# A change to a kernel

A Trainium2 kernel in Tile. Each change is traced through the code before it is run; then its result is given, and at the end why.

## The inputs

From the reference program:

~~~python
D_MODEL = 2048
BATCH = 1
SEQ = 512
DEPTH = 1
SWA_Q_HEADS = 32
SWA_KV_HEADS = 4
SWA_HEAD_DIM = 64
SWA_WINDOW = 128
SWA_BLOCK = 128
ROPE_THETA = 500000.0
ROPE_DIM = SWA_HEAD_DIM // 4
DN_K_HEADS = 16
DN_V_HEADS = 32
DN_HEAD_K = 128
DN_HEAD_V = 128
DN_CONV = 4
DN_CHUNK = 64
EPS = 1e-6
SWA_Q = SWA_Q_HEADS * SWA_HEAD_DIM
SWA_KV = SWA_KV_HEADS * SWA_HEAD_DIM
DN_KEY = DN_K_HEADS * DN_HEAD_K
DN_VAL = DN_V_HEADS * DN_HEAD_V
DN_CONV_CH = 2 * DN_KEY + DN_VAL
IN_SIZES = (SWA_Q, SWA_KV, SWA_KV, SWA_Q, DN_CONV_CH, DN_VAL, DN_V_HEADS, DN_V_HEADS, D_MODEL, D_MODEL)
IN_WIDTH = sum(IN_SIZES)
kernel_name = "hybrid_swa_sink_gated_deltanet_adaln"
_drawn_inputs = setup_inputs
def setup_inputs(seed: int = 0) -> dict:
    key = jax.random.key(seed)
    ks = jax.random.split(key, 20)
    D = D_MODEL
    nrm = jax.random.normal
    x = nrm(ks[0], (BATCH, SEQ, D), jnp.float32)
    c = nrm(ks[1], (BATCH, D), jnp.float32)
    offs = jax.random.randint(ks[2], (BATCH, 1), 0, 4096, dtype=jnp.int32)
    positions = (jnp.arange(SEQ, dtype=jnp.int32)[None, :] + offs).astype(jnp.int32)
    w_ada = nrm(ks[3], (DEPTH, D, 3 * D), jnp.float32) * (0.5 * D ** -0.5)
    b_ada = nrm(ks[4], (DEPTH, 3 * D), jnp.float32) * 0.01
    norm_w = 1.0 + 0.02 * nrm(ks[5], (DEPTH, D), jnp.float32)
    w_in = nrm(ks[6], (DEPTH, D, IN_WIDTH), jnp.float32) * (D ** -0.5)
    q_norm_w = 1.0 + 0.02 * nrm(ks[7], (DEPTH, SWA_HEAD_DIM), jnp.float32)
    k_norm_w = 1.0 + 0.02 * nrm(ks[8], (DEPTH, SWA_HEAD_DIM), jnp.float32)
    sinks = nrm(ks[9], (DEPTH, SWA_Q_HEADS), jnp.float32)
    conv_w = nrm(ks[10], (DEPTH, DN_CONV, DN_CONV_CH), jnp.float32) * 0.5
    a_log = jnp.log(jax.random.uniform(ks[11], (DEPTH, DN_V_HEADS), jnp.float32, 1.0, 16.0))
    dt = jnp.exp(jax.random.uniform(ks[12], (DEPTH, DN_V_HEADS), jnp.float32,
                                    float(np.log(1e-3)), float(np.log(1e-1))))
    dt_bias = dt + jnp.log(-jnp.expm1(-dt))
    dn_norm_w = 1.0 + 0.02 * nrm(ks[13], (DEPTH, DN_HEAD_V), jnp.float32)
    w_o_swa = nrm(ks[14], (DEPTH, SWA_Q, D), jnp.float32) * (SWA_Q ** -0.5)
    w_o_dn = nrm(ks[15], (DEPTH, DN_VAL, D), jnp.float32) * (DN_VAL ** -0.5)
    w_out = nrm(ks[16], (DEPTH, D, D), jnp.float32) * (D ** -0.5)
    return {"x": x, "c": c, "positions": positions, "w_ada": w_ada, "b_ada": b_ada,
            "norm_w": norm_w, "w_in": w_in, "q_norm_w": q_norm_w, "k_norm_w": k_norm_w,
            "sinks": sinks, "conv_w": conv_w, "a_log": a_log, "dt_bias": dt_bias,
            "dn_norm_w": dn_norm_w, "w_o_swa": w_o_swa, "w_o_dn": w_o_dn, "w_out": w_out}
def setup_inputs(seed=0):
    import zlib
    import numpy as np
    out = dict(_drawn_inputs(seed))
    spreads = {}
    factors = {'b_ada': 8.0,
     'norm_w': 8.0,
     'q_norm_w': 8.0,
     'k_norm_w': 8.0,
     'sinks': 8.0,
     'a_log': 2.78,
     'dn_norm_w': 8.0}
    for name, (base, spread) in spreads.items():
        noise = np.random.default_rng([zlib.crc32(name.encode()), seed]).standard_normal(out[name].shape)
        drawn = base * np.exp(spread * noise) if base else spread * noise
        out[name] = __import__('jax').numpy.asarray(drawn.astype(out[name].dtype))
    for name, factor in factors.items():
        out[name] = (out[name] * factor).astype(out[name].dtype)
    return out
~~~

## The kernel

This version passes the check below. Parts that the changes do not touch are left out, as marked.

~~~python
import math
from contextlib import ExitStack, contextmanager, nullcontext
import concourse.bass as bass
import concourse.tile as tile
from concourse import mybir
F32 = mybir.dt.float32
F32R = mybir.dt.float32r
I32 = mybir.dt.int32
AF = mybir.ActivationFunctionType
ALU = mybir.AluOpType
AX = mybir.AxisListType
PSUM = bass.MemoryType.PSUM
DRAM = bass.MemoryType.DRAM
P = 128
T = 512
D = 2048
KT = D // P
NTB = T // P
EPS = 1e-6
KH = 16
VH = 32
QH = 32
HD = 64
NEG = -1e30
TWO_PI_HI = 6.28125
TWO_PI_MID = 0.0019350051879882812
# ... lines 27 to 32 stand in the diff
    def __init__(self, tc, a, out, dbg=None, stop=None):
        self.tc = tc
        self.nc = tc.nc
        self.a = a
        self.out = out
        self.dbg = dbg or {}
        self.stop = stop
    def dump(self, name, ap):
        if name in self.dbg:
            self.nc.sync.dma_start(out=self.dbg[name], in_=ap)
    def split(self, hi, lo, src):
        self.nc.scalar.copy(out=hi, in_=src)
        self.nc.vector.tensor_tensor(out=lo, in0=src, in1=hi.bitcast(F32), op=ALU.subtract)
    def rsqrt(self, pool, x, n, tag, bufs=None):
        nc = self.nc
        yi = pool.tile([P, n], I32, tag=tag + "y", name=tag + "y", bufs=bufs)
        t = pool.tile([P, n], F32, tag=tag + "t", name=tag + "t", bufs=bufs)
        nc.vector.tensor_scalar(out=yi, in0=x.bitcast(I32), scalar1=-0.5, scalar2=MAGIC, op0=ALU.mult, op1=ALU.add)
        y = yi.bitcast(F32)
        for _ in range(3):
            nc.vector.scalar_tensor_tensor(out=t, in0=y, scalar=-0.5, in1=y, op0=ALU.mult, op1=ALU.mult)
            nc.vector.tensor_tensor(out=t, in0=t, in1=x, op=ALU.mult)
# ... lines 55 to 61 stand in the diff
        return entry
    def beside(self, gen, rate=1.0, queue="dn"):
        self.side.setdefault(queue, []).append([gen, rate, 0.0])
# ... lines 65 to 74 stand in the diff
                e[2] += e[1]
                while e in self.slow and e[2] >= e[3]:
                    e[2] -= e[3]
                    self.step_slow(e)
        for q in list(self.side.values()):
            if not q:
                continue
            q[0][2] += q[0][1]
            while q and q[0][2] >= 1.0:
                q[0][2] -= 1.0
                if next(q[0][0], True):
                    q.pop(0)
    @contextmanager
    def behind(self):
        n, last = len(self.nc.cur_bb.bb.instructions), self.last_mm
        yield
        for i in self.nc.cur_bb.bb.instructions[n:]:
            self.tc.add_manual_dep(
                i, last.name, mybir.DependencyInfo(mybir.DependencyClass.NoSync, mybir.DependencyReason.DATA),
                reason="behind",
            )
    def in_turn(self, op):
        if self.turn is not None:
            self.tc.add_manual_dep(
                op.ins, self.turn, mybir.DependencyInfo(mybir.DependencyClass.NoSync, mybir.DependencyReason.DATA),
# ... lines 100 to 108 stand in the diff
        try:
            e[3] = next(e[0])
        except StopIteration:
            self.slow.remove(e)
    def drain_live(self):
# ... lines 114 to 120 stand in the diff
            self.step_slow(e)
    def launch(self, f):
        f()
        yield
    def drain(self, queue):
        for gen, _, _ in self.side.get(queue, []):
            for _ in gen:
                pass
        self.side[queue] = []
    def mixed(self):
        order = [("k", g) for g in range(NST, 8)]
        mb = iter(range(NFIRST, KT))
        for g in range(8, KH):
            order.append(("k", g))
            order += [("mb", next(mb)) for _ in range(1 + g % 2)]
        return order + [("mb", j) for j in mb]
    def plan(self):
        a, jobs = self.a, []
        wi = lambda name, t: jobs.append((name, a["w_ch"][t]))
        jobs += [(f"st{u}", a["w_st"][u]) for u in range(KT // 2)]
        for j in range(NFIRST):
            wi(f"mb{j}", 96 + j)
        for kind, j in self.mixed():
            wi(f"{kind}{j}", (16 if kind == "k" else 96) + j)
        ma = lambda r: [wi(f"ma{j}", 146 + j) for j in r]
        ma(range(0, 3))
        for g in range(KH):
            wi(f"q{g}", g)
            for e in (2 * g, 2 * g + 1):
                wi(f"v{e}", 32 + e)
            for e in (2 * g, 2 * g + 1):
                wi(f"z{e}", 64 + e)
        ma(range(3, 5))
        ma(range(5, 7))
        for m, (name, _, w) in enumerate(self.od_order()):
            src = a["w_od"][w] if w else self.od_d[name]
            jobs += [(f"od{m}_{b}", src[b]) for b in range(8)]
        ma(range(7, 9))
        for t in range(2):
            wi(f"ak{t}", 128 + t)
        for n in range(4):
            for j in range(4):
                wi(f"aq{4 * n + j}", 112 + 4 * n + j)
            for j in range(4):
                wi(f"ag{4 * n + j}", 130 + 4 * n + j)
        ma(range(9, 16))
        jobs += [(f"os{j}", a["w_os"][j]) for j in range(KT)]
        self.jobs = jobs
    def prime(self):
        self.job_load = self.half_split = self.half_used = 0
        self.raws, self.halves, self.due = {}, {}, []
        self.raw_in, self.wmore = {}, None
        for _ in range(2):
            self.load_job()
    def load_job(self):
        j = self.job_load
        pool = self.wmore if sum(p is self.wraw for p in self.raw_in.values()) == 2 else self.wraw
        if j < len(self.jobs) and pool:
            src = self.jobs[j][1]
            raw = pool.tile([P, 2048], F32, tag="raw", name="raw")
            self.raw_in[j] = pool
            self.nc.sync.dma_start(out=raw[:, : src.shape[-1]], in_=src)
            self.raws[j] = raw
            self.job_load += 1
    def split_half(self):
        n = self.half_split
        j = n // 2
        if j < len(self.jobs):
            w = self.jobs[j][1].shape[-1] // 2
            raw = self.raws[j]
            hi = self.whl.tile([P, 1024], F32R, tag="whi", name="whi")
            lo = self.whl.tile([P, 1024], F32R, tag="wlo", name="wlo")
            self.split(hi[:, :w], lo[:, :w], raw[:, (n % 2) * w : (n % 2 + 1) * w])
            self.halves[n] = (hi, lo)
            self.half_split += 1
            if n % 2:
                del self.raws[j], self.raw_in[j]
                self.due.append(self.load_job)
    def half(self, name):
        n = self.half_used
        assert self.jobs[n // 2][0] == name, (self.jobs[n // 2][0], name)
        while self.half_split <= n:
            self.split_half()
        return self.halves.pop(n)
    def half_done(self):
        self.half_used += 1
        self.due.append(self.split_half)
    def weight_tick(self):
        due, self.due = self.due, []
        for f in due:
            f()
    def mm3(self, ps, w, x, first, last):
        nc = self.nc
        (wh, wl), (xh, xl) = w, x
        nc.tensor.matmul(ps, lhsT=wh, rhs=xh, start=first, stop=False)
        nc.tensor.matmul(ps, lhsT=wh, rhs=xl, start=False, stop=False)
        self.last_mm = nc.tensor.matmul(ps, lhsT=wl, rhs=xh, start=False, stop=last).ins
    def channel_tile(self, name, xh=None, xl=None):
        xh, xl = (self.hh, self.hl) if xh is None else (xh, xl)
        ps = self.pmm.tile([P, T], F32, tag="mm", name="mm")
        for kt in range(KT):
            if kt % 8 == 0:
                hi, lo = self.half(name)
            s = slice((kt % 8) * P, (kt % 8) * P + P)
            self.mm3(ps, (hi[:, s], lo[:, s]), (xh[:, kt, :], xl[:, kt, :]), kt == 0, kt == KT - 1)
            if kt % 2:
                self.pump()
            if kt % 8 == 7:
                self.half_done()
        return ps
    def merge_gate(self, name, j, dst):
        ps = self.channel_tile(f"{name}{j}")
        th = self.gwk.tile([P, T], F32, tag="mth", name="mth")
        self.nc.scalar.activation(th, ps, AF.Tanh, scale=0.5)
        def store():
            self.nc.sync.dma_start(out=dst[j], in_=th)
            yield
# ... lines 238 to 244 stand in the diff
            self.const = es.enter_context(tc.tile_pool(name="const", bufs=1))
            self.dram = es.enter_context(tc.tile_pool(name="scratch", bufs=1, space=DRAM))
            self.dnc_es = ExitStack()
            self.dnc = self.dnc_es.enter_context(tc.tile_pool(name="dnc", bufs=1, side="right"))
            self.v_d = self.dram.tile([2, P, T], F32, name="v_d")
            self.hpool = es.enter_context(tc.tile_pool(name="h", bufs=1))
            hh = self.hh = self.hpool.tile([P, KT, T], F32R, name="hh")
            hl = self.hl = self.hpool.tile([P, KT, T], F32R, name="hl")
            self.wraw = es.enter_context(tc.tile_pool(name="wraw", bufs=2, reuse_waits="tile"))
            self.whl = es.enter_context(tc.tile_pool(name="whl", bufs=3, reuse_waits="tile"))
            self.side, self.live, self.slow = {}, [], []
            self.hold, self.keep_order, self.turn = 0, False, None
            self.od_d = {n: self.dram.tile([8, P, 2048], F32, name=f"od_{n}") for n in ("m7", "m5", "m6", "m4")}
            self.plan()
            self.psc_es = ExitStack()
            self.psc = self.psc_es.enter_context(tc.tile_pool(name="psc", bufs=4, space=PSUM, reuse_waits="tile"))
            with ExitStack() as st:
                self.startup(st)
            if self.stop == "startup":
                return
            self.ma_d = self.dram.tile([KT, P, T], F32, name="ma_d")
            self.mb_d = self.dram.tile([KT, P, T], F32, name="mb_d")
            self.ao_d = self.dram.tile([KT, P, T], F32, name="ao_d")
            self.yb_d = self.dram.tile([KT, P, T], F32, name="yb_d")
            self.gate_d = self.dram.tile([D], F32, name="gate_d")
            self.deltanet()
            self.psc_es.close()
            self.dnc_es.close()
            if self.stop == "deltanet":
                return
            self.y_d = self.dram.tile([KT, P, T], F32, name="y_d")
            self.branch_b()
            if self.stop == "branch_b":
                return
            self.attention()
            if self.stop == "attention":
                return
            self.finish()
    def consts(self):
        nc, a, const = self.nc, self.a, self.const
        def load(name, shape, src, dt=F32):
            t = const.tile(shape, dt, name=name)
            nc.sync.dma_start(out=t, in_=src)
            return t
        self.cT = load("cT", [P, KT], a["c"])
        self.ident = load("ident", [P, P], a["k_ident"])
        yield
        self.ones = const.tile([P, P], F32, name="ones")
        nc.vector.memset(self.ones, 1.0)
        self.b_ada = load("b_adaT", [P, 48], a["b_ada"])
        self.norm_w = load("norm_wT", [P, KT], a["norm_w"])
        yield
        self.convh = self.dnc.tile([P, 64, 4], F32, name="convh")
        nc.sync.dma_start(out=self.convh, in_=a["conv_w"])
        nc.vector.tensor_scalar(out=self.convh, in0=self.convh, scalar1=0.5, scalar2=None, op0=ALU.mult)
        self.dnw = load("dnw", [P, 1], a["dn_norm_w"])
        self.dnwh = const.tile([P, 1], F32, name="dnwh")
        nc.vector.tensor_scalar(out=self.dnwh, in0=self.dnw, scalar1=0.5, scalar2=None, op0=ALU.mult)
        yield
    def startup(self, st):
        tc, nc, a, const = self.tc, self.nc, self.a, self.const
        sp = st.enter_context(tc.tile_pool(name="st1", bufs=1, reuse_waits="tile"))
        s2 = st.enter_context(tc.tile_pool(name="st2", bufs=2, reuse_waits="tile"))
        pa = st.enter_context(tc.tile_pool(name="st_acc", bufs=1, space=PSUM, reuse_waits="tile"))
        acc, loads = {}, {}
        def load_ada(kt):
            for j in range(2):
                wa = s2.tile([P, D], F32, tag="wa", name="wa", bufs=6)
                nc.sync.dma_start(out=wa, in_=a["w_ada_ss"][kt, j])
                loads[kt, j] = wa
        consts = self.consts()
        next(consts)
        xts = []
        for tb in range(NTB):
            xt = s2.tile([P, D], F32, tag="wa", name="xt", bufs=6)
            nc.sync.dma_start(out=xt, in_=a["x"][tb * P : (tb + 1) * P, :])
            xts.append(xt)
# ... lines 322 to 326 left out
        self.sc = const.tile([P, KT], F32, name="silu_c")
        nc.vector.scalar_tensor_tensor(out=self.sc, in0=th, scalar=1.0, in1=ch, op0=ALU.add, op1=ALU.mult)
# ... lines 329 to 334 left out
        nc.vector.tensor_copy(out=scr, in_=self.sc.unsqueeze(2).to_broadcast([P, KT, 32]))
        scb = sp.tile([P, D], F32, name="silu_cb")
        for q in range(4):
            ps = self.psc.tile([P, 4, P], F32, tag="sc", name="cbp")
            for c in range(4):
                w = self.sc[:, 4 * q + c : 4 * q + c + 1].to_broadcast([P, P])
                nc.tensor.matmul(ps[:, c, :], lhsT=w, rhs=self.ident, start=True, stop=True)
# ... lines 342 to 392 left out
        for tb in range(NTB):
# ... lines 394 to 400 left out
            nc.vector.tensor_scalar(out=dg, in0=self.ident, scalar1=r, scalar2=None, op0=ALU.mult)
            for q in range(4):
                i = n % 7
                ps = pa.tile([P, 4, P], F32, tag=f"x{i}", name="xtp") if i < 3 else self.psc.tile([P, 4, P], F32, tag="sc", name="xtp")
                for c in range(4):
                    nc.tensor.matmul(ps[:, c, :], lhsT=xt[:, (4 * q + c) * P : (4 * q + c + 1) * P], rhs=dg, start=True, stop=True)
                dst = xnT[:, 4 * q : 4 * q + 4, tb * P : (tb + 1) * P]
                if q % 2:
                    nc.vector.tensor_copy(out=dst, in_=ps)
                else:
                    nc.scalar.copy(out=dst, in_=ps)
# ... lines 412 to 423 left out
        self.acc_k = [self.psc.tile([P, T], F32, tag="sc", name=f"k{n}") for n in range(NST)]
# ... lines 425 to 446 left out
    def gates(self, sp):
        nc, a, dnc = self.nc, self.a, self.dnc
        pt = self.ptp
        bd = sp.tile([P, NTB, 2 * VH], F32, name="bd")
        S = [P, NTB, VH]
        self.sums = sp.tile([P, 4, P], F32, name="sums")
# ... lines 453 to 458 left out
        pb = pt.tile([P, NTB, 2 * VH], F32, tag="tp", name="pb")
        for c in range(NTB):
            nc.tensor.transpose(pb[:, c, :], self.ba[:, c * P : (c + 1) * P], self.ident[: 2 * VH, : 2 * VH])
# ... lines 462 to 487 left out
        pg = pt.tile([P, 4, P], F32, tag="tp", name="pg")
# ... lines 489 to 507 left out
        for src, dst in ((G, self.g_rows), (EG, self.eg_rows), (beta, self.b_rows)):
            yield 1
            pr = pt.tile([VH, T], F32, tag="tp", name="pr")
            for c in range(NTB):
                nc.tensor.transpose(pr[:, c * P : (c + 1) * P], src[:, c, :], self.ident)
            rows = sp.tile([VH, T], F32, tag="rows", name="rows", bufs=2)
            nc.vector.tensor_copy(out=rows, in_=pr)
            nc.sync.dma_start(out=dst, in_=rows)
# ... lines 516 to 532 left out
    def deltanet(self):
# ... lines 534 to 543 left out
        with ExitStack() as ps:
            self.pmm = ps.enter_context(tc.tile_pool(name="pmm", bufs=2, space=PSUM, reuse_waits="tile"))
            self.ptp = ps.enter_context(tc.tile_pool(name="ptp", bufs=2, space=PSUM, reuse_waits="tile"))
# ... lines 547 to 579 left out
            with ExitStack() as sb:
                wk = sb.enter_context(tc.tile_pool(name="dnB", bufs=2, reuse_waits="tile"))
                self.tt = []
                for n in range(4):
                    t = wk.tile([P, NTB, P], F32, tag=f"tt{n}", name=f"tt{n}", bufs=1)
                    nc.gpsimd.memset(t[HD:P, :, 0:HD], 0.0)
                    self.tt.append(t)
                self.wmore = sb.enter_context(tc.tile_pool(name="wmore", bufs=1, reuse_waits="tile"))
                self.load_job()
                for g in range(KH):
# ... lines 590 to 593 left out
                    if g == 8:
                        self.drain_slow(s1)
                        es1.close()
                        late = ps.enter_context(tc.tile_pool(name="late", bufs=1, side="right", reuse_waits="tile"))
                        self.beside(self.ordered(self.gate(late)), 0.125, "gate")
# ... lines 599 to 606 left out
    def ordered(self, gen):
        for _ in range(1000):
            with self.behind():
                if next(gen, self) is self:
# ... lines 611 to 645 left out
    def keys(self, wk, g, ps):
# ... lines 647 to 650 left out
        pt = self.ptp.tile([P, T], F32, tag="tp", name="ptk")
        self.transpose4(pt, lambda c: y[:, c * P : (c + 1) * P])
        ss = self.sumsq(wk, pt)
# ... lines 654 to 660 left out
        for c in range(NTB):
            nc.scalar.activation(k[:, c, :], pt[:, c * P : (c + 1) * P], AF.Copy, scale=rk[:, c : c + 1])
# ... lines 663 to 665 left out
        pt = self.ptp.tile([P, T], F32, tag="tp", name="ptkT")
        self.transpose4(pt, lambda c: k[:, c, :])
        nc.sync.dma_start(out=self.k_d[g], in_=k.rearrange("p c d -> p (c d)"))
        kT = wk.tile([P, T], F32, tag="kT", name="kT")
        nc.scalar.copy(out=kT, in_=pt)
        yield 2
        pk = self.ptp.tile([P, NTB, P], F32, tag="tp", name="pkk")
# ... lines 673 to 689 left out
        self.keys_done.append(g)
    def sumsq(self, wk, pt):
        ss = wk.tile([P, NTB], F32, tag="ss", name="ss")
        for c in range(NTB):
            junk = wk.tile([P, P], F32, tag="junk", name="junk", bufs=1)
            self.nc.scalar.activation(junk, pt[:, c * P : (c + 1) * P], AF.Square, accum_out=ss[:, c : c + 1])
# ... lines 696 to 730 left out
        while b not in self.solve_in:
            yield 1.0
        A, bet = self.solve_in[b]
        nb = wk.tile([P, HD], F32, tag=f"nbet{b}", name="nbet", bufs=1)
        eng.tensor_scalar(out=nb, in0=bet, scalar1=-1.0, scalar2=None, op0=ALU.mult)
        for q in range(4):
            s = slice(q * 16, (q + 1) * 16)
            eng.tensor_tensor(out=A[:, s], in0=A[:, s], in1=nb.unsqueeze(1).to_broadcast([P, 16, HD]), op=ALU.mult)
            yield 1.2
        eng.memset(A.rearrange("u j i -> u (j i)")[:, 0 : HD * HD : HD + 1], 1.0)
        for m in range(1, HD - 1):
            n = HD - 1 - m
            yield 0.1 + 0.00115 * m * n
            tmp = wk.tile([P, 1024], F32, tag=f"atmp{b}", name="atmp", bufs=1)
            t = tmp[:, : m * n].rearrange("p (j i) -> p j i", j=m)
            eng.tensor_tensor(
                out=t,
                in0=A[:, m : m + 1, m + 1 :].to_broadcast([P, m, n]),
                in1=A[:, :m, m : m + 1].to_broadcast([P, m, n]),
                op=ALU.mult,
            )
            yield 0.1 + 0.00115 * m * n
            eng.tensor_tensor(out=A[:, :m, m + 1 :], in0=A[:, :m, m + 1 :], in1=t, op=ALU.add)
        rows = self.ta_d[b].rearrange("h c i j -> (h c) (i j)")
        tmp = wk.tile([P, 1024], F32, tag=f"atmp{b}", name="atmp", bufs=1)
        for q in range(8):
            t = tmp[:HD, q % 2 * 512 : q % 2 * 512 + 512]
            nc.scalar.copy(
                out=t.rearrange("p (i j) -> p i j", j=HD), in_=A[:HD, :, q * 8 : (q + 1) * 8].rearrange("u j i -> u i j")
            )
            yield 1.0
            nc.sync.dma_start(out=rows[:, q * 512 : (q + 1) * 512], in_=t)
        for q in range(4):
            yield 1.2
            s = slice(q * 16, (q + 1) * 16)
            eng.tensor_tensor(out=A[:, s], in0=A[:, s], in1=bet[:, s].unsqueeze(2).to_broadcast([P, 16, HD]), op=ALU.mult)
            if q % 2 == 0:
                continue
            yield 1.5
            s = slice((q - 1) * 16, (q + 1) * 16)
            for k2 in range(2):
                u = slice(k2 * HD, (k2 + 1) * HD)
                nc.sync.dma_start(
                    out=self.ts_d[b, k2].rearrange("h c j i -> (h c) j i")[:, s], in_=A[u, s]
                )
    def heads(self, wk, g):
        st = {"z": []}
        self.go(self.queries(wk, g, self.channel_tile(f"q{g}"), st), 0)
        for e in range(2):
            self.go(self.values(wk, g, e, self.channel_tile(f"v{2 * g + e}"), st), 0)
        for e in range(2):
            self.go(self.zgate(wk, self.channel_tile(f"z{2 * g + e}"), st), 0)
    def zgate(self, wk, ps, st):
        nc = self.nc
        zh = wk.tile([P, T], F32, tag="z", name="zh", bufs=2)
        nc.scalar.activation(zh, ps, AF.Copy, scale=self.dnwh)
        th = wk.tile([P, T], F32, tag="th", name="zth")
        nc.scalar.activation(th, ps, AF.Tanh, scale=0.5)
        yield 1
        nc.vector.scalar_tensor_tensor(out=zh, in0=th, scalar=1.0, in1=zh, op0=ALU.add, op1=ALU.mult)
        st["z"].append(zh)
    def values(self, wk, g, e, ps, st):
        nc = self.nc
        y = wk.tile([P, T], F32, tag="y", name="yv", bufs=3)
        yield from self.conv(wk, ps, 32 + 2 * g + e, y)
        yield 2
        pt = self.ptp.tile([P, T], F32, tag="tp", name="ptv")
        self.transpose4(pt, lambda c: y[:, c * P : (c + 1) * P])
        vt = wk.tile([P, NTB, P], F32, tag="vt", name="vt", bufs=3)
        nc.scalar.copy(out=vt.rearrange("p c d -> p (c d)"), in_=pt)
        st[f"v{e}"] = vt
    def queries(self, wk, g, ps, st):
        nc = self.nc
        sl = lambda c: slice(c * P, (c + 1) * P)
        q = wk.tile([P, T], F32, tag="y", name="yq", bufs=3)
        yield from self.conv(wk, ps, g, q)
# ... lines 807 to 813 stand in the diff
        yield 3
        epsq = wk.tile([P, NTB], F32, tag="epsq", name="epsq")
        nc.vector.tensor_scalar(out=epsq, in0=ss, scalar1=EPS, scalar2=EPS * P, op0=ALU.add, op1=ALU.mult)
        yield 1
        for e in range(2):
            self.decay_mask(M[e], 2 * g + e)
        ta = wk.tile([P, NTB, HD], F32, tag="ta", name="ta", bufs=1)
        lab = wk.tile([P, NTB, HD], F32, tag="lab", name="lab", bufs=1)
        ts1 = wk.tile([P, NTB, HD], F32, tag="ts1", name="ts1", bufs=1)
        qd, TT = [], []
        for e in range(2):
            h = 2 * g + e
            qe = wk.tile([P, NTB, P], F32, tag="qe", name="qe", bufs=2)
            nc.sync.dma_start(out=qe.rearrange("p c i -> p (c i)"), in_=self.eg_rows[h].partition_broadcast(P))
            qd.append(qe)
            b, hl = h // 16, h % 16
            t = self.tt[h % 4]
            for k2 in range(2):
                s = slice(k2 * HD, (k2 + 1) * HD)
                nc.sync.dma_start(out=t[s, :, s], in_=self.ts_d[b, k2, hl].rearrange("c j i -> j c i"))
            s = slice(e * HD, (e + 1) * HD)
            nc.sync.dma_start(out=ta[s], in_=self.ta_d[b, hl].rearrange("c i j -> i c j"))
            nc.sync.dma_start(out=lab[s], in_=self.lab_d[h])
            if e:
                nc.sync.dma_start(out=ts1[0:HD], in_=self.ts_d[b, 1, hl].rearrange("c j i -> j c i"))
            TT.append(t)
        yield 3
        for e in range(2):
            nc.scalar.activation(M[e], M[e], AF.Exp)
        k = wk.tile([P, NTB, P], F32, tag="k", name="k")
        nc.sync.dma_start(out=k.rearrange("p c d -> p (c d)"), in_=self.k_d[g])
        yield 1
# ... lines 846 to 852 stand in the diff
        for e in range(2):
            nc.vector.tensor_tensor(out=M[e], in0=pqk, in1=M[e], op=ALU.mult)
        yield 2
        py = self.ptp.tile([P, NTB, HD], F32, tag="tp", name="py")
        own = [slice(0, HD), slice(HD, P)]
        for c in range(NTB):
            for e in range(2):
# ... lines 860 to 867 stand in the diff
        for e in range(2):
            nc.vector.tensor_tensor(
                out=TT[e][0:HD, :, HD:P],
                in0=pu[e][0:HD],
                in1=self.neg_beta[0:HD, :, 2 * g + e].unsqueeze(2).to_broadcast([HD, NTB, HD]),
                op=ALU.mult,
            )
        yield 2
        while "v1" not in st:
            yield 1
        yield 2
        yield from self.scan(wk, g, k, kT, TT, qd, M, epsq, st)
    def scan(self, wk, g, k, kT, TT, qd, M, epsq, st):
        nc = self.nc
        sl = lambda c: slice(c * P, (c + 1) * P)
        v = [st["v0"], st["v1"]]
        osb = wk.tile([P, 2, NTB, P], F32, tag="osb", name="osb", bufs=1)
        osq = wk.tile([P, 2, NTB], F32, tag="osq", name="osq")
        S = None
        for c in range(NTB):
            if c:
                pp = self.psc.tile([P, 2, P], F32, tag="sc", name="pp")
                nc.tensor.matmul(pp, lhsT=kT[:, sl(c)], rhs=S, start=True, stop=True)
                r = wk.tile([P, 2, P], F32, tag="r", name="r", bufs=1)
                for e in range(2):
                    nc.vector.scalar_tensor_tensor(
                        out=r[:, e, :], in0=pp[:, e, :], scalar=self.neg_eg[:, c, 2 * g + e : 2 * g + e + 1],
                        in1=v[e][:, c, :], op0=ALU.mult, op1=ALU.add,
                    )
                yield 2
            pv = self.psc.tile([P, 2, P], F32, tag="sc", name="pv")
            for e in range(2):
                nc.tensor.matmul(pv[:, e, :], lhsT=TT[e][:, c, :], rhs=r[:, e, :] if c else v[e][:, c, :], start=True, stop=True)
            vn = wk.tile([P, 2, P], F32, tag="vn", name="vn", bufs=2)
            nc.scalar.copy(out=vn, in_=pv)
            yield 1
            if c < NTB - 1:
                vs = wk.tile([P, 2, P], F32, tag="vs", name="vs", bufs=1)
                for e in range(2):
                    nc.vector.tensor_scalar(
                        out=vs[:, e, :], in0=vn[:, e, :], scalar1=self.kd[:, c, 2 * g + e : 2 * g + e + 1],
                        scalar2=None, op0=ALU.mult,
                    )
            yield 1
            po = self.psc.tile([P, 2, P], F32, tag="sc", name="po")
            if c < NTB - 1:
                pd = self.psc.tile([P, 2, P], F32, tag="sc", name="pd")
                nc.tensor.matmul(pd, lhsT=k[:, c, :], rhs=vs, start=True, stop=True)
# ... lines 916 to 922 stand in the diff
                nc.scalar.activation(junk, po[:, e, :], AF.Square, accum_out=osq[:, e, c : c + 1])
            if c < NTB - 1:
                Sn = wk.tile([P, 2, P], F32, tag="S", name="S", bufs=2)
                if c == 0:
                    nc.vector.tensor_copy(out=Sn, in_=pd)
                else:
                    for e in range(2):
                        nc.vector.scalar_tensor_tensor(
                            out=Sn[:, e, :], in0=S[:, e, :], scalar=self.egl[:, c, 2 * g + e : 2 * g + e + 1],
                            in1=pd[:, e, :], op0=ALU.mult, op1=ALU.add,
                        )
                S = Sn
                yield 2
        yield 2
        z = st["z"]
        while len(z) < 2:
            yield 1
        self.hold = 6
        ms = wk.tile([P, 2, NTB], F32, tag="ms", name="ms")
        for e in range(2):
            nc.vector.scalar_tensor_tensor(
                out=ms[:, e, :], in0=osq[:, e, :], scalar=1.0 / P, in1=epsq, op0=ALU.mult, op1=ALU.add
            )
        ro = self.rsqrt(wk, ms.rearrange("p e c -> p (e c)"), 2 * NTB, "ro")
        yield 1
        for e in range(2):
            of = osb[:, e]
            nc.vector.tensor_tensor(
# ... lines 951 to 960 stand in the diff
        nc = self.nc
        TT, STT = nc.vector.tensor_tensor, nc.vector.scalar_tensor_tensor
        lo, hi = slice(0, 256), slice(256, 512)
        TT(out=s[:, 0], in0=z[0][:, hi], in1=z[1][:, hi], op=ALU.subtract)
        STT(out=s[:, 1], in0=s[:, 0], scalar=-1.0, in1=z[0][:, lo], op0=ALU.mult, op1=ALU.subtract)
        TT(out=s[:, 2], in0=z[0][:, lo], in1=z[0][:, hi], op=ALU.add)
        STT(out=s[:, 3], in0=s[:, 1], scalar=-1.0, in1=z[1][:, lo], op0=ALU.mult, op1=ALU.subtract)
        yield 4
        for q, src in ((slice(0, 1), z[0][:, lo].unsqueeze(1)), (slice(1, 3), z[1].rearrange("p (q t) -> p q t", q=2)), (slice(3, 7), s)):
            nc.sync.dma_start(out=self.oq_d[q, g // 2].rearrange("q p k t -> p q k t")[:, :, g % 2, :], in_=src)
    def branch_b(self):
        tc, nc, a = self.tc, self.nc, self.a
        with ExitStack() as es:
            self.pmm = es.enter_context(tc.tile_pool(name="pmmb", bufs=6, space=PSUM, reuse_waits="tile"))
            self.ptp = es.enter_context(tc.tile_pool(name="ptpb", bufs=2, space=PSUM, reuse_waits="tile"))
            wk = es.enter_context(tc.tile_pool(name="bwk", bufs=2, reuse_waits="tile"))
            self.gwk = es.enter_context(tc.tile_pool(name="gwkb", bufs=1, reuse_waits="tile"))
            k1 = wk.tile([P, 2, 2, T], F32, name="k1", bufs=1)
            k5 = wk.tile([P, 2, 2, T], F32, name="k5", bufs=1)
            order = self.od_order()
            raws, parts, c = {}, {}, {}
            def load(u):
                if u < 56:
                    raws[u] = wk.tile([P, 2, 256], F32, tag="oraw", name="oraw", bufs=4)
                    nc.sync.dma_start(out=raws[u], in_=self.oq_d[order[u // 8][1], u % 8])
            def split(u):
                if u < 56:
                    parts[u] = [wk.tile([P, 2, 256], F32R, tag="o" + x, name="o" + x, bufs=8) for x in "hl"]
                    self.split(*parts[u], raws.pop(u))
                    load(u + 4)
            def evict(name, n, t, ps):
                TT = nc.vector.tensor_tensor
                u1, u5 = k1[:, n, t], k5[:, n, t]
                if name in ("m1", "m5"):
                    nc.scalar.copy(out=u1 if name == "m1" else u5, in_=ps)
                    return
                if name == "m6":
                    TT(out=u1, in0=ps, in1=u1, op=ALU.add)
                    TT(out=u5, in0=u1, in1=u5, op=ALU.add)
                    return
                r = c[t] = wk.tile([P, T], F32, tag="c", name="c", bufs=6)
                if name == "m2":
                    TT(out=r, in0=ps, in1=u1, op=ALU.add)
                elif name == "m7":
                    TT(out=u1, in0=ps, in1=u1, op=ALU.add)
                    TT(out=r, in0=ps, in1=u5, op=ALU.add)
                elif name == "m4":
                    TT(out=r, in0=ps, in1=u1, op=ALU.subtract)
                else:
                    nc.vector.scalar_tensor_tensor(out=r, in0=ps, scalar=-1.0, in1=u5, op0=ALU.mult, op1=ALU.subtract)
                if t:
                    half, side = {"m2": (0, 0), "m7": (1, 1), "m4": (1, 0), "m3": (0, 1)}[name]
                    self.go(self.od_store(wk, half, 8 * side + 4 * n, (c[0], c[1])), 2)
            for u in range(4):
                load(u)
            for j in range(3):
                for u in (2 * j, 2 * j + 1):
                    split(u)
                if j < 2:
                    self.merge_gate("ma", 5 + j, self.ma_d)
            for m, (name, _, _) in enumerate(order):
                ps = {}
                for kt in range(KT):
                    u = 8 * m + kt // 2
                    if kt % 2 == 0:
                        split(u + 6)
                    oh, ol = parts[u]
                    hi, lo = self.half(f"od{m}_{kt // 2}")
                    for n in range(2):
                        w = slice(n * T, n * T + T)
                        for t in range(2):
                            if kt == 0:
                                ps[n, t] = self.pmm.tile([P, T], F32, tag="mm", name="od")
                            x = (oh[:, kt % 2, t * P : t * P + P], ol[:, kt % 2, t * P : t * P + P])
                            self.mm3(ps[n, t], x, (hi[:, w], lo[:, w]), kt == 0, kt == KT - 1)
# ... lines 1036 to 1044 left out
    def od_store(self, wk, half, j, c):
# ... lines 1046 to 1048 left out
        for q in range(2):
            t = wk.tile([P, 2, 256], F32, tag="bth", name="bth", bufs=3)
            nc.sync.dma_start(out=t, in_=self.mb_d[j + 2 * q : j + 2 * q + 2].rearrange("j p t -> p j t")[:, :, tsl])
            mb.append(t)
        yield 4
        for q in range(2):
            pt = self.ptp.tile([P, 2, 256], F32, tag="tp", name="pty")
            for i in range(2):
                for t in range(2):
                    s = slice((2 * q + i) * P, (2 * q + i) * P + P)
                    nc.tensor.transpose(pt[:, i, t * P : t * P + P], c[t][:, s], self.ident)
            yield 1
            y = wk.tile([P, 2, 256], F32, tag="yb", name="yb", bufs=3)
            nc.vector.scalar_tensor_tensor(out=y, in0=mb[q], scalar=1.0, in1=pt, op0=ALU.add, op1=ALU.mult)
# ... lines 1063 to 1106 left out
    def attention(self):
        tc, nc, a = self.tc, self.nc, self.a
        with ExitStack() as es:
            self.pmm = es.enter_context(tc.tile_pool(name="pmma", bufs=2, space=PSUM, reuse_waits="tile"))
            self.ptp = es.enter_context(tc.tile_pool(name="ptpa", bufs=2, space=PSUM, reuse_waits="tile"))
            self.psS = es.enter_context(tc.tile_pool(name="pS", bufs=3, space=PSUM, reuse_waits="tile"))
            self.gwk = es.enter_context(tc.tile_pool(name="gwka", bufs=1, reuse_waits="tile"))
            self.psO = es.enter_context(tc.tile_pool(name="pO", bufs=1, space=PSUM, reuse_waits="tile"))
# ... lines 1115 to 1121 left out
            for i in range(2):
                t = keep.tile([P, T], F32, name=f"partner{i}")
                nc.gpsimd.memset(t, 0.0)
                self.partner.append(t)
# ... lines 1126 to 1154 left out
    def value_tokens(self, t, i):
        pt = self.ptp.tile([P, NTB, P], F32, tag="tp", name="ptva")
        for c in range(NTB):
            self.nc.tensor.transpose(pt[:, c, :], t[:, c * P : (c + 1) * P], self.ident)
        self.nc.vector.tensor_copy(out=self.vtok_a[:, :, i * P : (i + 1) * P], in_=pt)
        yield
    def key_pair(self, rwk, t, ps, blk, kw, kd):
# ... lines 1162 to 1167 left out
        pss = self.ptp.tile([P, T], F32, tag="tp", name="kss")
# ... lines 1169 to 1179 left out
    def group(self, wk, kd, n, blk, mask, sink, qw):
        nc = self.nc
        qs, sqs = [], []
        for p in range(4):
# ... lines 1184 to 1189 left out
            sqs.append(sq)
            qs.append(q)
# ... lines 1192 to 1198 left out
    def out_gate(self, wk, ps, sg, done):
# ... lines 1200 to 1205 left out
        done.append(1)
    def scales(self, wk, sqs, blk, rs):
        nc = self.nc
        pt = self.ptp.tile([P, T], F32, tag="tp", name="qss")
        for c in range(NTB):
            sl = slice(c * P, (c + 1) * P)
            for p in range(4):
                nc.tensor.matmul(pt[32 * p : 32 * p + 32, sl], lhsT=blk[:, 48:80], rhs=sqs[p][:, sl], start=True, stop=True)
        sb = wk.tile([P, T], F32, tag="th", name="ssb", bufs=1)
        nc.vector.tensor_copy(out=sb, in_=pt)
        yield 2
        pt = self.ptp.tile([P, NTB, P], F32, tag="tp", name="pss")
        for c in range(NTB):
            nc.tensor.transpose(pt[:, c, :], sb[:, c * P : (c + 1) * P], self.ident)
        ss = wk.tile([P, NTB, 8], F32, tag="ss", name="ss")
        nc.vector.tensor_scalar(
            out=ss.rearrange("p c (q e) -> p c q e", e=2), in0=pt.rearrange("p c (q r) -> p c q r", r=32)[:, :, :, 0:32:16],
# ... lines 1223 to 1225 left out
    def attend(self, wk, kd, n, mask, sink, qs, rs, sg, done):
        nc = self.nc
        ao = wk.tile([P, 4, T], F32, tag="ao", name="ao", bufs=1)
        for i in range(NTB):
# ... lines 1230 to 1235 left out
            for pp in range(2):
                tl = []
                for e in range(2):
                    ps = self.psS.tile([P, 2, 2 * P], F32, tag="S", name="S")
                    t = wk.tile([P, 2, 2 * P], F32, tag="sm", name="sm", bufs=5)
                    tl.append((ps, t))
# ... lines 1242 to 1280 left out
            for kb in kbs:
                for e in range(2):
                    pt = self.ptp.tile([P, T], F32, tag="tp", name="pP")
                    self.transpose4(pt, lambda p: sm[2 * p + e][:, kb * P : (kb + 1) * P])
                    pT = wk.tile([P, T], F32, tag="pT", name="pT", bufs=4)
                    if e:
                        nc.scalar.copy(out=pT, in_=pt)
                    else:
                        nc.vector.tensor_copy(out=pT, in_=pt)
                    pTs[e, kb] = pT
                yield 2
            po = self.psO.tile([P, 4, P], F32, tag="O", name="O")
            for p in range(4):
                for kb in kbs:
                    for e in range(2):
                        nc.tensor.matmul(
                            po[e * HD : (e + 1) * HD, p, :],
# ... lines 1298 to 1302 left out
            nc.vector.tensor_tensor(out=ao[:, :, isl], in0=po, in1=sg[:, :, isl], op=ALU.mult)
# ... lines 1304 to 1372 left out
    def out_load(self):
        j = self.wnext
        if j < 28:
            n, m, i = j // 14, j // 2 % 7, j % 2
            name, _, q = self.out_order()[m]
# ... lines 1378 to 1382 left out
    def output(self, es, wk, A):
# ... lines 1384 to 1398 left out
        for _ in range(2):
# ... lines 1400 to 1406 left out
        def columns(n, c, t, src, sign, x=None):
            csl = slice(c * 1024 + n * T, c * 1024 + n * T + T)
            nc.vector.scalar_tensor_tensor(out=src, in0=src, scalar=sign, in1=gt[:, c, :], op0=ALU.mult, op1=ALU.mult)
            dst = self.out[t * P : (t + 1) * P, csl]
            if x is None:
                nc.gpsimd.dma_start(out=dst, in_=src, accum_op=ALU.add)
            else:
                nc.vector.tensor_tensor(out=src, in0=src, in1=x, op=ALU.add)
                nc.sync.dma_start(out=dst, in_=src)
# ... lines 1416 to 1452 left out
        for i, (n, m, p) in enumerate(items):
            name, s, _ = order[m]
# ... lines 1455 to 1472 left out
            if p == 3:
                todo.append((n, name))
        for f in todo:
            evict(*f)
    def gate(self, wk):
# ... lines 1478 to 1485 left out
        for i in range(2 * KT):
            yield
            s = self.sc[:, i // 2 : i // 2 + 1]
# ... lines 1489 to 1495 left out
        for c in range(4):
# ... lines 1497 to 1499 left out
            ps = self.ptp.tile([P, T], F32, tag="tp", name="pgate")
# ... lines 1501 to 1577 left out
~~~

## The check

Each version is built for the chip and then run in the instruction-level simulator with its race detector on. The run must end, and the outputs must be finite and agree with the reference within bounds. A version can fail by a data race, a semaphore race, a deadlock, NaN or inf, wrong values, a read of memory that it has not written, or a refusal by the build. The simulator fills memory that was never written with NaN and refuses most reads of bytes that still belong to an earlier tile. Tile gives a tile its slot at its first write; tiles of one tag take their slots in the order in which the code first writes them, while other ready work may be reordered; a deadlock over slots is found when the kernel is built. The race detector takes semaphore waits and drains, with what follows from them, as order. Queue order serves between TensorE's matmuls and transposes, except in the row-tile case below; on another engine it does not order a compute instruction's write after an earlier compute instruction's read, whatever the distance. It also counts as data races, when nothing orders them, two engines on one PSUM bank and 32-partition quadrant, reads included; two matmuls from different row tiles of one tiling mode into one bank and quadrant; and two Pool instructions in which different Q7 cores both read or both write the same 16 partitions, the cores being counted from each operand's start partition. A wait on an engine's compute instruction covers its earlier compute instructions. Most reads of SBUF or PSUM bytes last written under another tensor's name are refused, padding included.

## Change 1, to the kernel above

~~~diff
--- before.py
+++ after.py
@@ -27,6 +27,7 @@
 TWO_PI_LO = 3.0199159819567e-07
 MAGIC = float(0x5F3759DF)
 NST = 4
+JOIN = 100
 NFIRST = 3
 STW = 320 + NST * P
 class Layer:
@@ -55,7 +56,7 @@
             self.chain = nc.vector.scalar_tensor_tensor(out=y, in0=t, scalar=1.5, in1=y, op0=ALU.add, op1=ALU.mult)
         return y
     def go(self, gen, delay=1):
-        self.live.append([gen, delay])
+        self.live.append([gen, delay, 0])
     def paced(self, gen, budget):
         entry = [gen, budget, 0.0, 0.0]
         self.slow.append(entry)
@@ -65,10 +66,17 @@
     def pump(self):
         self.weight_tick()
         with self.behind() if self.keep_order else nullcontext():
+            self.small = None
+            late = [e for e in self.live if e[2]]
             for e in list(self.live):
-                e[1] -= 1
-                if e[1] <= 0:
-                    self.step(e)
+                if e not in late:
+                    e[1] -= 1
+                    if e[1] <= 0:
+                        self.step(e)
+            for e in late:
+                e[2] -= 1
+                if self.small or not e[2]:
+                    self.step_joined(e)
         held, self.hold = self.hold > 0, max(self.hold - 1, 0)
         with self.behind():
             for e in [] if held else list(self.slow):
@@ -100,9 +108,20 @@
                 reason="in turn",
             )
         self.turn = op.ins.name
+    def step_joined(self, e):
+        n, first = len(self.nc.cur_bb.bb.instructions), self.small
+        self.step(e)
+        for i in self.nc.cur_bb.bb.instructions[n:] if first else []:
+            if i.engine == mybir.EngineType.PE:
+                self.tc.add_manual_dep(
+                    i, first, mybir.DependencyInfo(mybir.DependencyClass.NoSync, mybir.DependencyReason.DATA), reason="join"
+                )
     def step(self, e):
+        e[2] = 0
         try:
             e[1] = next(e[0]) or 1
+            if e[1] >= JOIN:
+                e[1], e[2] = 1, e[1] - JOIN + 1
         except StopIteration:
             self.live.remove(e)
     def step_slow(self, e):
@@ -114,7 +133,7 @@
         while self.live:
             for e in list(self.live):
                 e[1] -= 1
-                if e[1] <= 0:
+                if e[1] <= 0 or e[2]:
                     self.step(e)
     def drain_slow(self, e):
         while e in self.slow:
@@ -238,7 +257,7 @@
         self.go(store(), 2)
     def transpose4(self, dst, src_cols):
         for c in range(4):
-            self.nc.tensor.transpose(dst[:, c * P : (c + 1) * P], src_cols(c), self.ident)
+            self.small = self.nc.tensor.transpose(dst[:, c * P : (c + 1) * P], src_cols(c), self.ident).ins.name
     def build(self):
         tc, nc, a = self.tc, self.nc, self.a
         with ExitStack() as es:
@@ -807,7 +826,8 @@
         M = [self.decay_load(wk, 2 * g + e) for e in range(2)]
         kT = wk.tile([P, T], F32, tag="kT", name="kT")
         nc.sync.dma_start(out=kT, in_=self.kT_d[g])
-        yield 2
+        yield 1
+        yield JOIN + 1
         pt = self.ptp.tile([P, T], F32, tag="tp", name="ptq")
         self.transpose4(pt, lambda c: q[:, sl(c)])
         ss = self.sumsq(wk, pt)
@@ -846,7 +866,7 @@
         for e in range(2):
             qf = qd[e].rearrange("p c i -> p (c i)")
             self.in_turn(nc.gpsimd.tensor_tensor(out=qf, in0=qf, in1=q, op=ALU.mult))
-        yield 1
+        yield JOIN + 4
         pqk = self.ptp.tile([P, NTB, P], F32, tag="tp", name="pqk")
         for c in range(NTB):
             nc.tensor.matmul(pqk[:, c, :], lhsT=kT[:, sl(c)], rhs=q[:, sl(c)], start=True, stop=True)
@@ -860,8 +880,9 @@
                 nc.tensor.matmul(py[own[1 - e], c, :], lhsT=lab[own[e], c, :], rhs=ta[own[e], c, :], start=True, stop=True)
         Y = wk.tile([P, NTB, HD], F32, tag="Y", name="Y", bufs=1)
         nc.vector.tensor_copy(out=Y, in_=py)
-        yield 2
-        pu = [self.ptp.tile([P, NTB, HD], F32, tag="tp", name="pu") for _ in range(2)]
+        yield 1
+        yield JOIN + 3
+        pu = [pool.tile([P, NTB, HD], F32, tag=tag, name="pu") for pool, tag in ((self.ptp, "tp"), (self.psc, "sc"))]
         for c in range(NTB):
             nc.tensor.matmul(pu[0][0:HD, c, :], lhsT=Y[HD:P, c, :], rhs=TT[0][HD:P, c, HD:P], start=True, stop=True)
             nc.tensor.matmul(pu[1][0:HD, c, :], lhsT=Y[0:HD, c, :], rhs=ts1[0:HD, c, :], start=True, stop=True)
@@ -916,7 +937,8 @@
             for e in range(2):
                 if c:
                     nc.tensor.matmul(po[:, e, :], lhsT=qd[e][:, c, :], rhs=S[:, e, :], start=True, stop=False)
-                nc.tensor.matmul(po[:, e, :], lhsT=M[e][:, c, :], rhs=vn[:, e, :], start=c == 0, stop=True)
+                m = nc.tensor.matmul(po[:, e, :], lhsT=M[e][:, c, :], rhs=vn[:, e, :], start=c == 0, stop=True)
+                self.small = m.ins.name
             nc.scalar.copy(out=osb[:, :, c, :], in_=po)
             for e in range(2):
                 junk = wk.tile([P, P], F32, tag="junk", name="junk", bufs=1)
@@ -951,10 +973,11 @@
                 out=of, in0=of, in1=ro[:, e * NTB : (e + 1) * NTB].unsqueeze(2).to_broadcast([P, NTB, P]), op=ALU.mult
             )
         yield 2
+        pts = [self.ptp.tile([P, T], F32, tag="tp", name="pto") for _ in range(2)]
         for e in range(2):
-            pt = self.ptp.tile([P, T], F32, tag="tp", name="pto")
-            self.transpose4(pt, lambda c: osb[:, e, c, :])
-            nc.vector.tensor_tensor(out=z[e], in0=pt, in1=z[e], op=ALU.mult)
+            self.transpose4(pts[e], lambda c: osb[:, e, c, :])
+        for e in range(2):
+            nc.vector.tensor_tensor(out=z[e], in0=pts[e], in1=z[e], op=ALU.mult)
             yield 1
         yield from self.head_sums(g, z, osb.rearrange("p e c i -> p (e c i)").rearrange("p (q t) -> p q t", q=4))
     def head_sums(self, g, z, s):
~~~

### Trace

1. Hunks in order.
- `JOIN = 100`: a constant.
- `go`: a live entry gains a third field `e[2]`, starting at 0.
- `pump`: resets `self.small`; entries with `e[2]` set are stepped after the others, through `step_joined`.
- `step_joined` and `step`: NoSync edges on TensorE instructions; a yield of 100 or more sets `e[2]`.
- `drain_live`: steps an entry at once if `e[2]` is set.
- `transpose4`: records the last transpose's name.
- `queries`: `ptq` (tag "tp"), `pqk` ("tp") and `pu` are now traced behind join yields.
- `pu[1]` moves from `ptp` tag "tp" (bufs 2) to `psc` tag "sc" (bufs 4).
- `scan`: the last `po` matmul's name is recorded.
- `scan` tail: both `pto` tiles ("tp") are transposed before either is read.

2. The counter. `yield JOIN + 1` gives `e[1], e[2] = 1, 2`. The next pump finds the entry in `late` and lowers `e[2]` to 1. It steps only if `self.small` is set; otherwise the pump after lowers it to 0 and steps. `JOIN + 4` gives 5 and `JOIN + 3` gives 4, so the delay is at most 5 pumps. `step` opens with `e[2] = 0`, so the field is cleared on every step. All other printed yields of live generators are at most 4 and stay under `JOIN`. Every generator still advances.

3. `if e not in late` compares lists by value. The first element is a generator object, distinct per entry, so no entry is mistaken for another. An entry that gains `e[2]` during the first loop is not in `late`, which was built earlier, so nothing is stepped twice in one pump.

4. Is `self.small` read before it exists? It is read only in the `late` loop and in `step_joined`, both reached after `self.small = None` in `pump`. `drain_live` calls `step`, which does not read it. `.ins` and `.name` are taken from builder results in `mm3`, `behind` and `in_turn`. The edge takes an instruction and a name, the form `in_turn` uses.

5. Can a join edge form a cycle? `first` is captured before `self.step(e)`, so it names an instruction traced earlier in the same pump. Each edge points from a later-traced instruction to an earlier one, as data edges do. Edges alone are acyclic. With `first` None the loop runs over an empty list.

6. Slots of "tp", 2 in number. A cycle needs a tile whose reader waits on a third "tp" tile's write. Holds that last across a yield in `queries`:
- `ptq`: four transposes, then `sumsq` reads it in the same step.
- `pqk`: written, and `tensor_tensor(out=M[e], in0=pqk, ...)` follows; any yield between them lies in lines not printed.
- `py`: copied into `Y` in the same step.
- `pu[0]`: read in the same step as far as printed.
None of these readers needs a later "tp" tile, so each slot frees without outside help.

7. The `pts` hunk takes both "tp" slots. Trace order: `pts[0]` written, `pts[1]` written, `z[0]` multiply reads `pts[0]`, `yield 1`, `z[1]` multiply reads `pts[1]`, `yield 1`. Between the two reads another generator may trace a tile X of "tp". X needs the slot of `pts[0]`, whose reader is already traced and needs only `z[0]` and `pts[0]`. A second tile X2 in that pump needs either the slot of `pts[1]` or the slot of X. The reader of `pts[1]` needs `z[1]`, ready since `while len(z) < 2`, and `pts[1]`; it has no data edge to X2. If X2's VectorE reader were fixed ahead of it on the queue the cycle would close, but other ready work may be reordered, and X's slot frees once its own reader runs. Under `keep_order`, `behind` only ties instructions to the earlier `last_mm`. An earlier holder such as `pqk` delays `pts[1]` until its readers run, and those need `M[e]` only. No certain cycle.

8. The lambda `lambda c: osb[:, e, c, :]` is called inside `transpose4` during the same trip of `e`, so `pts[0]` takes head 0 and `pts[1]` head 1. `head_sums` reuses `osb` as scratch after both transposes, with tracked write-after-read edges. The values match the old loop.

9. `pu[1]` in "sc". Size: 4 × 64 × 4 B = 1024 B per partition, padded to one bank; the tag already holds `[P, T]` fp32 tiles of 2048 B. Banks in `deltanet`: psc 4 + pmm 2 + ptp 2 = 8, unchanged. `psc_es.close()` comes after `self.deltanet()`, so the pool is open. `acc_k` held all 4 "sc" slots in startup; its consumption is in lines left out, and `scan` already draws `pv` from this tag straight after the `pu` step.

10. Row tiles. `pu[0]` matmuls read partitions 64 to 127 and `pu[1]` matmuls read 0 to 63, both writing partitions 0 to 63. The Trainium skill, PSUM page, states that different row tiles must not write one bank and quadrant together. The two tiles are live at once in different pools, hence different banks. Could `pu[1]` race with a neighbour in "sc"? A scan of head pair g−1 can be running, holding `pp`, `pv`, `po`, `pd`. On trip c = 1: `pp` is read into `r` before its yield, `pv` into `vn`, `po` into `osb` and `junk`, `pd` into `Sn`. Counted by traced step, at most `po` and `pd` are held together, plus `pu[1]` makes 3 of 4. A slot's next writer waits on the release, which depends on the VectorE read `in0=pu[e][0:HD]`, and that read waited on the matmuls. That semaphore chain orders the reuse. Only partitions 0 to 63 are written and read, each matmul with `start=True`, so stale bits play no part.

11. Shifted timing against data handed over by trace order. `q` is complete after `yield from self.conv`. The join before `pqk` follows `in_turn(nc.gpsimd.tensor_tensor(out=qf, ...))` within one generator. `"v1"` and `z` are guarded by polling loops. A query chain runs longer by at most about 1 + 4 + 3 pumps, against 40 pumps per `g` (5 channel tiles × 8). Does `queries(g+1)` overwrite single-buffered tiles early? `ta`, `lab`, `ts1`, `Y` are finished before `scan`. `qe` has bufs 2 and both are read through `scan(g)` up to c = 3; `queries(g+1)` traces its `qe` loads about 7 pumps after its start. If `scan(g)` has not yet traced its last `qd` read, the load waits for the release. Counting yields for g: the `conv` yields and those of `values` are not printed, so the pump at which `scan` ends cannot be formed. `scan` takes about 4 + 6 + 6 + 4 = 20 pumps after a lead-in near 20 to 28, while the next `qe` load also moves 0 to 1 pumps later and follows `conv`. The persistent `self.tt[h % 4]` alternates pairs, so g+1 writes other tiles than g reads; g+2 starts 80 pumps on. New tiles wait for slots rather than clobber, and `scan(g)` reads no tile of g+1.

12. Weighing. No step reached a certain fault. Values are unchanged and bank use stays at 8. The possible fault ranking first is a slot deadlock on "tp" or "qe" from the longer chains and the double hold in `pts`. The riskiest new access is the write to `pts[1]` with both slots taken; it is closed by `tensor_tensor(out=z[e], in0=pts[e], ...)` for e = 0, traced before the first yield. The forecast is a pass.

Verdict before the run: it passes the check (chance of passing: 77 in 100).

### Result

The version passed the check.

## Why change 1 passed

A near version failed with a data race:

~~~text
PsumBankConflict: PSUM bank conflict (core 0): PE WRITE(pu_5044) and the earlier PE WRITE(pu_5044) both use PSUM bank 7, partitions 0-31, and nothing orders them: the earlier instruction is PE instruction #2493 and engine PE is only synchronized with PE instructions through #2458. PSUM collision: two Tensor Engine matmuls from different row tiles (stationary operands at SBUF partitions 64 and 0, tiling mode 64x64) write the same PSUM bank quadrant (partitions 0-63 and 0-63) without ordering. The PE array runs different row tiles of one tiling mode concurrently; on trn2 this is NRT error 1004 (PSUM_COLLISION) at 4 or more fp32 columns per matmul and silently wrong sums at 1-2 columns.
[cut]
~~~

From that version to this one:

~~~diff
--- before.py
+++ after.py
@@ -883,6 +883,5 @@
         yield 1
         yield JOIN + 3
-        pu = self.ptp.tile([P, 2, NTB, HD], F32, tag="tp", name="pu")
-        pu = [pu[:, 0], pu[:, 1]]
+        pu = [pool.tile([P, NTB, HD], F32, tag=tag, name="pu") for pool, tag in ((self.ptp, "tp"), (self.psc, "sc"))]
         for c in range(NTB):
             nc.tensor.matmul(pu[0][0:HD, c, :], lhsT=Y[HD:P, c, :], rhs=TT[0][HD:P, c, HD:P], start=True, stop=True)
~~~

The weak spot is the pair of `pu` matmuls. On each trip of `c`, `pu[0]` takes `lhsT=Y[HD:P, c, :]` (start partition 64) and `pu[1]` takes `lhsT=Y[0:HD, c, :]` (start partition 0), and both write partitions 0-63. These are two row tiles, issued back to back.

The deciding rule comes from the Trainium skill, "PSUM — Partial Sum Buffer": different row tiles of one tiling mode must not write one bank and quadrant at once, and queue order does not separate them. The message states the same rule.

The near version packed both halves into one tile, `[P, 2, NTB, HD]`: 2 × 4 × 64 × 4 B = 2048 B, exactly one bank. Its message names `pu_5044` twice, bank 7, stationary operands at partitions 64 and 0, tiling mode 64x64, which matches these two matmuls.

The line that prevents this is `for pool, tag in ((self.ptp, "tp"), (self.psc, "sc"))`. It makes two tiles of 1024 B each, padded to a bank, in separate pools, so they lie in separate banks. The kernel before the change was protected in the same way, by two live "tp" tiles from `for _ in range(2)`. The passing version was not run on a chip.

The trace in hindsight. Step 10 decided it: two row tiles, two pools, two banks. Step 12 named the `pts[1]` write as riskiest; the near version's fault lay in `pu`.

Two counts of step 11 hold. "at most about 1 + 4 + 3": the yields go from 2, 1, 2 pumps to at most 3, 5, 5, so 1 + 4 + 3 = 8 holds. "4 + 6 + 6 + 4 = 20": the trips take 4, 6, 6, 4, which holds too. Step 11 is false where it says that the yields of `values` are not printed: its own `yield 2` is printed, and only those of `conv` are left out. Its "about 7 pumps after its start" counts only the yields that follow `conv`.

Step 6 is false where it says that a yield after `pqk` would lie in lines not printed: the diff prints lines 846 to 852, the reads of `pqk` start at line 853, and no yield stands between. Step 9 (`acc_k`) and step 11 (`conv` yields) rested on left-out lines. The pass settles the "tp" and "qe" deadlock doubts of steps 7 and 11 for this build.

To carry over. When a change merges or moves PSUM tiles, compare the start partitions of the matmuls' stationary operands: two row tiles of one tiling mode writing the same quadrants need separate banks, as separate tiles give them, or a wait or an explicit drain between them, even when both outputs would fit in one 2 KiB bank.
